# A change to a kernel

A Trainium2 kernel in raw Bass. Each change is traced through the code before it is run; then its result is given, and at the end why.

## The inputs

From the reference program:

~~~python
D_MODEL = 1024
BATCH = 1
SEQ = 512
DEPTH = 2
RET_HEADS = 4
RET_QK_DIM = 128
RET_V_DIM = 256
RET_QK_W = RET_HEADS * RET_QK_DIM
RET_V_W = RET_HEADS * RET_V_DIM
RET_CHUNK = 128
ROPE_BASE = 10000.0
POOL_WINDOWS = (2, 4, 8, 16)
POOL_GROUPS = 4
POOL_GROUP_DIM = D_MODEL // 8
POOL_W = POOL_GROUPS * POOL_GROUP_DIM
N_BRANCH = 2
IN_W = 2 * RET_QK_W + 2 * RET_V_W + POOL_W + N_BRANCH * D_MODEL
IN_SPLITS = (RET_QK_W, 2 * RET_QK_W, 2 * RET_QK_W + RET_V_W, 2 * RET_QK_W + 2 * RET_V_W,
             2 * RET_QK_W + 2 * RET_V_W + POOL_W, 2 * RET_QK_W + 2 * RET_V_W + POOL_W + D_MODEL)
N_EXPERTS = 16
N_GROUPS = 4
EXPERTS_PER_GROUP = N_EXPERTS // N_GROUPS
TOP_K = 2
D_EXPERT = D_MODEL // 2
MOE_BLOCK = 256
EPS = 1e-6
kernel_name = "hybrid_retention_pool_grouped_moe_adaln"
_drawn_inputs = setup_inputs
def setup_inputs(seed: int = 0) -> dict:
    key = jax.random.key(seed)
    ks = jax.random.split(key, 20)
    f32 = jnp.float32
    nrm = lambda k, shape, sc: jax.random.normal(k, shape, f32) * sc
    return {
        "x": nrm(ks[0], (BATCH, SEQ, D_MODEL), 1.0),
        "c": nrm(ks[1], (BATCH, D_MODEL), 1.0),
        "w_ada": nrm(ks[2], (DEPTH, D_MODEL, 6 * D_MODEL), 0.5 * D_MODEL ** -0.5),
        "b_ada": nrm(ks[3], (DEPTH, 6 * D_MODEL), 0.02),
        "norm1_g": 1.0 + nrm(ks[4], (DEPTH, D_MODEL), 0.02),
        "norm2_g": 1.0 + nrm(ks[5], (DEPTH, D_MODEL), 0.02),
        "w_in": nrm(ks[6], (DEPTH, D_MODEL, IN_W), D_MODEL ** -0.5),
        "w_ret_o": nrm(ks[7], (DEPTH, RET_V_W, D_MODEL), RET_V_W ** -0.5),
        "pool_w": nrm(ks[8], (DEPTH, POOL_GROUPS, POOL_GROUP_DIM, POOL_GROUP_DIM), POOL_GROUP_DIM ** -0.5),
        "pool_scale": 1.0 + nrm(ks[9], (DEPTH, POOL_W), 0.1),
        "w_pool_o": nrm(ks[10], (DEPTH, POOL_W, D_MODEL), POOL_W ** -0.5),
        "w_out": nrm(ks[11], (DEPTH, D_MODEL, D_MODEL), D_MODEL ** -0.5),
        "w_router": nrm(ks[12], (D_MODEL, N_EXPERTS), D_MODEL ** -0.5),
        "b_router": nrm(ks[13], (N_EXPERTS,), 0.01),
        "w_e_gate": nrm(ks[14], (DEPTH, N_EXPERTS, D_MODEL, D_EXPERT), D_MODEL ** -0.5),
        "w_e_up": nrm(ks[15], (DEPTH, N_EXPERTS, D_MODEL, D_EXPERT), D_MODEL ** -0.5),
        "w_e_down": nrm(ks[16], (DEPTH, N_EXPERTS, D_EXPERT, D_MODEL), D_EXPERT ** -0.5),
        "final_g": 1.0 + nrm(ks[17], (D_MODEL,), 0.02),
    }
def setup_inputs(seed=0):
    import zlib
    import numpy as np
    out = dict(_drawn_inputs(seed))
    spreads = {}
    factors = {}
    for name, (base, spread) in spreads.items():
        noise = np.random.default_rng([zlib.crc32(name.encode()), seed]).standard_normal(out[name].shape)
        drawn = base * np.exp(spread * noise) if base else spread * noise
        out[name] = __import__('jax').numpy.asarray(drawn.astype(out[name].dtype))
    for name, factor in factors.items():
        out[name] = (out[name] * factor).astype(out[name].dtype)
    return out
~~~

## The kernel

This version passes the check below. Parts that the changes do not touch are left out, as marked.

~~~python
from contextlib import ExitStack
import numpy as np
import concourse.bass as bass
from concourse import mybir
F32 = mybir.dt.float32
F32R = mybir.dt.float32r
I32 = mybir.dt.int32
ALU = mybir.AluOpType
ACT = mybir.ActivationFunctionType
AX = mybir.AxisListType.X
P = 128
D = 1024
T = 512
DEPTH = 2
NT = T // P
HEADS = 4
DK = 128
DV = 256
WINDOWS = (2, 4, 8, 16)
NE = 16
NG = 4
EPS = 1e-6
CAP = 128
LEVELS = T // CAP
NOV = 2 * T // CAP - 1
NSLOT = (NE + NOV) * CAP
GROUPS = [("q", 4), ("k", 4), ("v0", 4), ("v1", 4), ("u", 4), ("g0", 4), ("g1", 4), ("ap0", 4), ("P0", 2),
# ... lines 28 to 33 left out
MIX = sum(n for _, n in GROUPS)
EXP = 12
PROD = MIX + EXP * NE
NADA = 12
ADA_PIECES = 4
RAW_SLOTS = 8
W_SLOTS = 4
PRE = 4 * ADA_PIECES
RAW_MIX = MIX + NADA * ADA_PIECES
# ... lines 43 to 53 left out
STREAM = layer_stream()
RAW_OF_W = {s[1]: r for r, s in enumerate(STREAM) if s[0] == "w"}
# ... lines 56 to 112 left out
def build(nc, w, x_in, c_in, consts, rotary, ada_rows, pool_w, pool_scale, final_g, out):
# ... lines 114 to 116 left out
    y_rows = nc.dram_tensor("y_rows", (NSLOT, D), F32, kind="Internal").ap()
    with ExitStack() as ctx:
        def sem(name):
            return ctx.enter_context(nc.semaphore(name))
        at = (nc.sbuf_base + 63) // 64 * 64
# ... lines 122 to 125 left out
        def sb(name, shape, dtype, offset):
            return nc.alloc_sbuf_tensor_at(name, shape, dtype, offset=offset)
# ... lines 128 to 130 left out
        hT_hi = sb("hT_hi", [P, 8, T], F32R, region(16))
        hT_lo = sb("hT_lo", [P, 8, T], F32R, region(16))
        A = region(32)
# ... lines 134 to 138 left out
        yT_lo = sb("yT_lo", [P, 8, T], F32R, A + 16384)
        xg = sb("xg", [P, 2, D], F32, A)
        xgT_hi = sb("xgT_hi", [P, 2, D], F32R, A + 8192)
        xgT_lo = sb("xgT_lo", [P, 2, D], F32R, A + 16384)
# ... lines 143 to 149 stand in the diff
        o_w = sb("o_w", [P, 1024], F32, A + 12288)
        o_sig = sb("o_sig", [P, 2, 256], F32, A + 16384)
        o_hid = sb("o_hid", [P, 512], F32, A + 18432)
        o_hidT = sb("o_hidT", [P, 4, P], F32, A + 20480)
        hot = sb("hot", [P, 2, NT, P], F32, A + 24576)
        B = region(16)
        y = sb("y", [P, NT, D], F32, B)
# ... lines 157 to 162 stand in the diff
        rope = sb("rope", [P, 2, NT, DK], F32, C)
        u = sb("u", [P, NT, 512], F32, C)
        mixT = sb("mixT", [P, 4, T], F32, C + 8192)
# ... lines 166 to 171 left out
        h_nat = sb("h_nat", [P, 2, D], F32, Dr)
        sig_ret = sb("sig_ret", [P, NT, 512], F32, Dr)
        shift_row = sb("shift_row", [P, D], F32, region(4))
        scale_row = sb("scale_row", [P, D], F32, region(4))
        gate_row = sb("gate_row", [P, D], F32, region(4))
# ... lines 177 to 179 left out
        tmp = sb("tmp", [P, 2, 512], F32, region(4))
        const = sb("const", [P, NCONST], F32, region((NCONST * 4 + 1023) // 1024))
        pw = sb("pw", [P, 4, P], F32, region(2))
        def small(name, n, dtype=F32):
            return sb(name, [P, n], dtype, region(((n * 4 + 63) // 64) * 64 / 1024))
        router_at = A + 8192
        def router_small(name, n):
            nonlocal router_at
            router_at += (n * 4 + 63) // 64 * 64
            return sb(name, [P, n], F32, router_at - (n * 4 + 63) // 64 * 64)
        pscale = small("pscale", 4)
        cond = small("cond", 8)
        cond_raw = small("cond_raw", 8)
        wr_hi = small("wr_hi", 8 * NE, F32R)
        wr_lo = small("wr_lo", 8 * NE, F32R)
        y_ss = small("y_ss", 16)
        y_std = small("y_std", 16)
        y_rs = small("y_rs", 16)
# ... lines 198 to 203 stand in the diff
        s4b = router_small("s4b", 16)
        rt = router_small("rt", 64)
        pairs = router_small("pairs", 96)
        r1 = router_small("r1", 4)
        top = router_small("top", 8)
        wts = small("wts", 8)
# ... lines 210 to 213 left out
        ovn = router_small("ovn", 16)
# ... lines 215 to 222 left out
        ov_base = small("ov_base", 1)
        slot_i = small("slot_i", 8, I32)
        idx = small("idx", 16, I32)
        ov_range = small("ov_range", 2, I32)
        ov_expert = small("ov_expert", NOV, I32)
        o_idx = small("o_idx", 1, I32)
        idx_next = small("idx_next", 2, I32)
        assert at <= 229344, at
        def k(name):
            o, n = CONST_AT[name]
            return const[:, o:o + n]
        ps = ctx.enter_context(nc.psum_tensor("ps", [P, 8, 512], F32))
        ident = k("ident")
# ... lines 236 to 238 left out
        w_used = sem("w_used")
# ... lines 240 to 243 left out
        unit_free = sem("unit_free")
# ... lines 245 to 249 left out
        x_std_ready = sem("x_std_ready")
        h_ready = sem("h_ready")
# ... lines 252 to 263 left out
        x_added = sem("x_added")
        x_final = sem("x_final")
        ada_mac = sem("ada_mac")
        ada_sum = sem("ada_sum")
        ada_row_ready = sem("ada_row_ready")
        ada_add_landed = sem("ada_add_landed")
        mod_stored = [sem(f"mod_stored{i}") for i in range(2)]
        x_saved = sem("x_saved")
        x_back = sem("x_back")
        rope_landed = sem("rope_landed")
        pw_landed = sem("pw_landed")
# ... lines 275 to 280 stand in the diff
        chosen_ready = sem("chosen_ready")
        pos_ready = sem("pos_ready")
        hot_ready = sem("hot_ready")
        idx_sum = sem("idx_sum")
        idx_ready = sem("idx_ready")
# ... lines 286 to 290 left out
        hid_ready = sem("hid_ready")
        hidT_ready = sem("hidT_ready")
# ... lines 293 to 300 stand in the diff
        ov_y = sem("ov_y")
        norm_done = sem("norm_done")
# ... lines 303 to 314 left out
        def unit_value(l, name, n):
            return l * NUNIT + (UNIT0[name] + n + 1)
        OV_STEPS = 22
        FILLS = 16 * -(-NOV * CAP // T)
        def apart(eng):
            eng.sem_inc(steps, 1)
# ... lines 321 to 327 left out
        def overflow_blocks(eng, l):
            apart(eng)
            start = eng.value_load(ov_range[0:1, 0:1], min_val=0, max_val=DEPTH * NOV)
            count = eng.value_load(ov_range[0:1, 1:2], min_val=0, max_val=NOV)
            return start, count
# ... lines 333 to 339 stand in the diff
            act.activation(cond[:], cond_raw[:], ACT.Sigmoid).then_inc(cond_sig, 1)
            def hi(l, q, r):
# ... lines 342 to 352 stand in the diff
                act.activation(dst, ps[:, bank].rearrange("p (a b) -> p a b", a=4) if len(dst.shape) == 3 else ps[:, bank],
                               ACT.Copy, scale=scale).then_inc(unit_hi, 1)
            def transposed_hi(l, name, dst, tiles, quads):
                n = 0
                for t in tiles:
                    for j in quads:
                        unit_hi_half(l, name, n, dst[:, 4 * j:4 * j + 4, t * P:(t + 1) * P])
                        n += 1
            def retention_head(l, h):
                for n in range(3):
                    i = 3 * h + n
                    act.wait_ge(kv_used, l * 12 + (i + 1 + 2))
                    act.activation(state[:, n], kv_sum[:, n], ACT.Copy, scale=GAMMA_C[h]).then_inc(state_ready, 1)
                for n in range(NT):
                    act.wait_ge(y_read, l * 16 + (4 * h + n + 1 + 2))
                    act.activation(y_sq[:], y[:, n, h * DV:(h + 1) * DV], ACT.Square,
                                   accum_out=y_ss[:, 4 * h + n:4 * h + n + 1])
# ... lines 370 to 373 left out
            def head_deviations(l, pair):
                act.activation(y_std[:, 8 * pair:8 * pair + 8], y_ss[:, 8 * pair:8 * pair + 8], ACT.Sqrt,
                               bias=k("eps"), scale=1.0 / DV).then_inc(y_std_ready, 1)
# ... lines 377 to 381 left out
            def read_group(l, g):
                name = NAMES[g]
                for t in range(NT):
                    if name in ("v0", "v1"):
                        half = int(name[1])
# ... lines 387 to 424 left out
            def expert(l, e, odd, last):
                E = l * NE + e
                q0 = l * PROD + e * EXP
# ... lines 428 to 436 left out
                def hidT(half):
                    act.wait_ge(hidT_ready, E * 2 + (half + 1))
                    act.activation(hidT_hi[:, 256 * half:256 * half + 256], ps[:, 6 + half, 0:256],
                                   ACT.Copy).then_inc(hidT_hi_ready, 1)
# ... lines 441 to 452 left out
                if not last:
                    hi_e(12)
                    hi_e(13)
# ... lines 456 to 476 stand in the diff
                        if LAST[NAMES[g]] == q:
                            read_group(l, g)
# ... lines 479 to 489 stand in the diff
                apart(act)
                with act.Fori(0, NE // 2 - 1) as j:
                    expert(l, j * 2, 0, False)
# ... lines 493 to 499 stand in the diff
                    with act.Fori(0, count) as slot:
                        b = slot + before
                        act.wait_ge(ov_step, b * OV_STEPS + 13)
                        for half in range(2):
# ... lines 504 to 518 stand in the diff
            v.sem_inc(y_read, 2)
            v.sem_inc(gated, 2)
# ... lines 521 to 528 left out
            v.sem_inc(x_final, NT)
            def lo(l, q, r):
                v.wait_ge(w_hi_ready, l * PROD + (q + 1))
                v.tensor_tensor(w_lo[:, q % W_SLOTS], raw[:, r % RAW_SLOTS], w_hi[:, q % W_SLOTS],
                                ALU.subtract).then_inc(raw_used, 1)
# ... lines 534 to 547 left out
            def ada_finish(a_all, scale):
# ... lines 549 to 554 left out
                one.then_inc(ada_row_ready, 1)
            for a in range(4):
# ... lines 557 to 559 left out
                             4 * a)
# ... lines 561 to 576 stand in the diff
                    if t >= 1:
                        for j in range(2):
                            unit_lo_half(l, name, 2 * (t - 1) + j, hT_hi, hT_lo, t - 1, j)
                for j in range(2):
                    unit_lo_half(l, name, 2 * (NT - 1) + j, hT_hi, hT_lo, NT - 1, j)
            def unit_lo_half(l, name, n, dst_hi, dst_lo, t, j):
# ... lines 583 to 585 left out
                v.tensor_tensor(dst_lo[where], ps[:, bank].rearrange("p (a b) -> p a b", a=4), dst_hi[where],
                                ALU.subtract).then_inc(unit_free, 1)
            def acc_wait(l, g, t):
                if t < 3:
                    v.wait_ge(acc_ready, l * (3 * NGROUP) + (3 * g + t + 1))
                else:
                    v.wait_ge(w_used, w_done(l, LAST[NAMES[g]]))
# ... lines 593 to 719 left out
            def route_tokens(l):
                lg3 = lg[:].rearrange("p (t e) -> p t e", e=NE)
# ... lines 722 to 733 left out
                def tt(dst, a, b, op):
                    one = v.tensor_tensor(dst, a, b, op)
                    v.drain()
                    return one
                def first_largest(dst3, src3, biggest, n, rev):
                    tt(dst3, src3, wide(biggest, n), ALU.is_equal)
                    tt(dst3, dst3, rev.unsqueeze(1).broadcast_to([P, NT, n]), ALU.mult)
                    v.tensor_reduce(r1[:], dst3, AX, ALU.max)
# ... lines 742 to 748 stand in the diff
                v.tensor_tensor(lg3, lg3, wide(r1[:]), ALU.subtract).then_inc(max_off, 1)
                v.wait_ge(exp_done, l + 1)
                v.tensor_reduce(r1[:], pr3, AX, ALU.add)
# ... lines 752 to 776 left out
                v.tensor_tensor(chosen[:], hot1[:], hot2[:], ALU.add).then_inc(chosen_ready, 1)
# ... lines 778 to 781 left out
                v.tensor_tensor(wts[:, 0:4], top[:, 0:4], r1[:], ALU.mult)
                v.tensor_tensor(wts[:, 4:8], top[:, 4:8], r1[:], ALU.mult)
# ... lines 784 to 796 stand in the diff
                    v.drain()
                for j in range(2):
# ... lines 799 to 804 stand in the diff
                v.drain()
# ... lines 806 to 830 left out
                tt(rt3, rt3, k("ecap").unsqueeze(1).broadcast_to([P, NT, NE]), ALU.add)
                tt(pos3, rt3, pos3, ALU.add)
                for j in range(2):
# ... lines 834 to 844 stand in the diff
                    cols = slice(512 * j, 512 * j + 512)
                    v.tensor_tensor(xgT_lo[:, slot, cols], ps[:, 4 + j], xgT_hi[:, slot, cols],
                                    ALU.subtract).then_inc(xgT_lo_ready, 1)
            def expert(l, e, odd, last):
                E = l * NE + e
                q0 = l * PROD + e * EXP
                def lo_e(n):
                    r = 12 * odd + n
                    v.wait_ge(w_hi_ready, q0 + (MIX + n + 1))
                    v.tensor_tensor(w_lo[:, n % W_SLOTS], raw[:, r % RAW_SLOTS], w_hi[:, n % W_SLOTS],
                                    ALU.subtract).then_inc(raw_used, 1)
                def hidden(half):
                    v.wait_ge(act_sig, E * 2 + (half + 1))
# ... lines 858 to 860 left out
                    v.tensor_tensor(hid[:, 256 * half:256 * half + 256], s, ps[:, half, 256:512],
                                    ALU.mult).then_inc(hid_ready, 1)
                def hidT(half):
                    v.wait_ge(hidT_hi_ready, E * 2 + (half + 1))
                    cols = slice(256 * half, 256 * half + 256)
# ... lines 866 to 879 left out
                if not last:
                    lo_e(12)
                    lo_e(13)
# ... lines 883 to 892 stand in the diff
                        if LAST[NAMES[g]] == q:
                            read_group(l, g)
                            misc(l, NAMES[g])
# ... lines 896 to 906 stand in the diff
                    expert(l, j * 2 + 1, 1, False)
                expert(l, NE - 2, 0, False)
                expert(l, NE - 1, 1, True)
                before, count = overflow_blocks(v, l)
                with v.If(count > 0):
                    v.wait_ge(w_used, l * PROD + (PROD + W_SLOTS))
                    apart(v)
                    with v.Fori(0, count) as slot:
# ... lines 915 to 920 left out
                        v.tensor_scalar(ov_base[:], ov_base[:], float(CAP), None, ALU.add).then_inc(ov_step, 1)
                        v.wait_ge(ov_step, b * OV_STEPS + 2)
                        v.tensor_copy(o_idx[:], ps[:, 6, 0:1]).then_inc(ov_step, 1)
                        v.wait_ge(ov_step, b * OV_STEPS + 4)
                        v.tensor_copy(o_xT[:, 0:4], ps[:, 4].rearrange("p (a b) -> p a b", a=4))
                        v.tensor_copy(o_xT[:, 4:8], ps[:, 5].rearrange("p (a b) -> p a b", a=4)).then_inc(ov_step, 1)
                        v.wait_ge(ov_step, b * OV_STEPS + 14)
# ... lines 928 to 930 left out
                        for half in range(2):
                            one = v.tensor_tensor(o_hid[:, 256 * half:256 * half + 256], o_sig[:, half],
                                                  ps[:, half, 256:512], ALU.mult)
                        one.then_inc(ov_step, 1)
# ... lines 935 to 959 stand in the diff
        def _(pe):
            pe.sem_inc(w_used, W_SLOTS)
            pe.sem_inc(xgT_ready, 2)
            pe.wait_ge(consts_landed, 16)
            def three_passes(dst, a_hi, a_lo, b_hi, b_lo, start, stop):
                pe.matmul(dst, a_lo, b_hi, start=start, stop=False)
                pe.matmul(dst, a_hi, b_lo, start=False, stop=False)
                return pe.matmul(dst, a_hi, b_hi, start=False, stop=stop)
            def group(l, g):
# ... lines 969 to 974 left out
                for j in range(n):
# ... lines 976 to 978 left out
                    for t in range(NT):
                        if j == 0:
                            pe.wait_ge(acc_free, l * (4 * NGROUP) + (4 * g + t + 1))
                        for i in range(2):
                            cols = slice(t * P, (t + 1) * P)
                            w_cols = slice(512 * i, 512 * i + 512)
                            mm = three_passes(ps[:, t], left_hi[:, 2 * j + i, cols], left_lo[:, 2 * j + i, cols],
                                              w_hi[:, s, w_cols], w_lo[:, s, w_cols],
                                              j == 0 and i == 0, j == n - 1 and i == 1)
                        if j == n - 1 and t < 3:
                            mm.then_inc(acc_ready, 1)
                    mm.then_inc(w_used, 1)
            def unit(l, name, n):
                pe.wait_ge(unit_free, l * NUNIT + (UNIT0[name] + n + 1))
                return ps[:, 4 + (UNIT0[name] + n) % 2]
            def units_done(l, name):
                n = UNITS[name]
                pe.wait_ge(unit_free, l * NUNIT + (UNIT0[name] + n + 2))
            def transposes(l, name, n, src):
                bank = unit(l, name, n)
# ... lines 999 to 1010 stand in the diff
                        cols = slice(n * P, (n + 1) * P)
                        one = pe.matmul(ps[:, 4 + h % 2, cols], kT[:, h, cols], qT[:, h, cols], start=True, stop=True)
# ... lines 1013 to 1099 left out
            def expert(l, e, odd, last):
                E = l * NE + e
                q0 = l * PROD + e * EXP
# ... lines 1103 to 1105 left out
                def gate_up(n):
                    half, j = n // 4, n % 4
# ... lines 1108 to 1110 left out
                    for i in range(2):
                        a = slice((2 * j + i) * P, (2 * j + i + 1) * P)
                        b = slice(512 * i, 512 * i + 512)
                        mm = three_passes(ps[:, half], xgT_hi[:, odd, a], xgT_lo[:, odd, a], w_hi[:, n % W_SLOTS, b],
                                          w_lo[:, n % W_SLOTS, b], j == 0 and i == 0, j == 3 and i == 1)
                    mm.then_inc(w_used, 1)
                def down(n):
# ... lines 1118 to 1123 left out
                    for i in range(2):
                        a = slice(j * P, (j + 1) * P)
                        b = slice(512 * i, 512 * i + 512)
                        mm = three_passes(ps[:, 2 + i], hidT_hi[:, a], hidT_lo[:, a], w_hi[:, n % W_SLOTS, b],
                                          w_lo[:, n % W_SLOTS, b], j == 0, j == 3)
                    mm.then_inc(w_used, 1)
                def hidden_transposes(half):
                    pe.wait_ge(hid_ready, E * 2 + (half + 1))
# ... lines 1132 to 1146 left out
                down(11)
            for a in range(4):
# ... lines 1149 to 1171 stand in the diff
                                  chosen[:, NE * s:NE * s + NE], start=s == 0, stop=s == t)
                for s in range(NT):
# ... lines 1174 to 1180 left out
                one.then_inc(idx_sum, 1)
                pe.wait_ge(acc_free, acc_value(l, NGROUP - 1, NT - 1))
                gathered_transposes(l * NE, 0)
                apart(pe)
                with pe.Fori(0, NE // 2 - 1) as j:
                    expert(l, j * 2, 0, False)
# ... lines 1187 to 1192 stand in the diff
                    apart(pe)
                    with pe.Fori(0, count) as slot:
                        b = slot + before
                        pe.wait_ge(ov_step, b * OV_STEPS + 1)
                        for n in range(8):
                            one = pe.matmul(ps[:, 6, 0:1], o_hot[:, n], k("tokid")[:, n % NT:n % NT + 1], start=n == 0, stop=n == 7)
                        one.then_inc(ov_step, 1)
                        pe.wait_ge(ov_x, b * 16 + 16)
                        pe.wait_ge(ov_step, b * OV_STEPS + 3)
                        for i in range(8):
                            one = pe.transpose(ps[:, 4 + i // 4, (i % 4) * P:(i % 4 + 1) * P], o_x[:, i * P:(i + 1) * P], ident)
                        one.then_inc(ov_step, 1)
                        pe.wait_ge(ov_step, b * OV_STEPS + 5)
                        for n in range(EXP):
                            if n == 8:
                                pe.wait_ge(ov_step, b * OV_STEPS + 15)
# ... lines 1209 to 1213 left out
                            for i in range(2):
                                piece = o_w[:, 512 * i:512 * i + 512]
                                if n < 8:
                                    mm = pe.matmul(ps[:, n // 4], o_xT[:, 2 * (n % 4) + i], piece,
                                                   start=n % 4 == 0 and i == 0, stop=n % 4 == 3 and i == 1)
                                else:
                                    mm = pe.matmul(ps[:, 2 + i], o_hidT[:, n - 8], piece, start=n == 8, stop=n == 11)
# ... lines 1221 to 1223 left out
        def _(pool):
# ... lines 1225 to 1233 left out
            for a in range(4):
                if a:
                    pool.wait_ge(ada_row_ready, a)
# ... lines 1237 to 1239 left out
            def broadcast_rows(dst, first, semaphore):
                src = mod[bass.ds(first, 2)].rearrange("a n -> (a n)").unsqueeze(0).broadcast_to([P, D])
                pool.dma_start(dst[:], src).then_inc(semaphore, 16)
            def expert(l, e, odd, last):
                E = l * NE + e
                if not last:
# ... lines 1246 to 1249 left out
                    pool.indirect_dma_start(xg[:, 1 - odd], None, h_rows,
                                            bass.IndirectOffsetOnAxis(ap=idx_next[:, 1 - odd:2 - odd], axis=0)
                                            ).then_inc(gathered[1 - odd], 16)
                pool.wait_ge(y_copied, E + 2)
# ... lines 1254 to 1266 stand in the diff
                pool.wait_ge(h_ready, l * 8 + 4)
                pool.wait_ge(x_saved, l * 16 + 16)
                apart(pool)
# ... lines 1270 to 1275 left out
                for a in range(NADA):
                    a_all = l * NADA + (4 + a)
                    pool.wait_ge(ada_row_ready, a_all)
# ... lines 1279 to 1281 left out
                    if a == 1:
                        for p in range(2):
                            pool.wait_ge(mod_stored[p], l * 96 + 48)
                        apart(pool)
                        broadcast_rows(gate_row, l * NADA + 4, gate_landed)
                    if a == 5:
                        for p in range(2):
                            pool.wait_ge(mod_stored[p], l * 96 + 80)
# ... lines 1290 to 1295 left out
                pool.wait_ge(x_added, l * 8 + 8)
                for p in range(2):
                    pool.wait_ge(mod_stored[p], l * 96 + 96)
                apart(pool)
                broadcast_rows(gate_row, l * NADA + 10, gate_landed)
                for t in range(NT):
# ... lines 1302 to 1307 stand in the diff
                apart(pool)
                pool.indirect_dma_start(xg[:, 0], None, h_rows, bass.IndirectOffsetOnAxis(ap=idx[:, 0:1], axis=0)
# ... lines 1310 to 1315 left out
                expert(l, NE - 1, 1, True)
                for p in range(2):
# ... lines 1318 to 1323 stand in the diff
                    with pool.Fori(0, count) as slot:
                        b = slot + before
                        e = pool.value_load(ov_expert[0:1, bass.ds(slot, 1)], min_val=0, max_val=NE - 1)
                        pool.wait_ge(ov_step, b * OV_STEPS + 3)
# ... lines 1328 to 1330 left out
                        for n in range(EXP):
                            pool.wait_ge(ov_step, b * OV_STEPS + (5 + n if n < 8 else 17 + n - 8))
# ... lines 1333 to 1335 left out
                        pool.wait_ge(ov_step, b * OV_STEPS + OV_STEPS)
                        apart(pool)
                        pool.dma_start(y_rows[bass.ds(slot * CAP + NE * CAP, CAP)], o_y[0:CAP]).then_inc(ov_y, 16)
                        pool.wait_ge(ov_y, b * 16 + 16)
# ... lines 1340 to 1352 stand in the diff
                apart(pool)
                pool.dma_start(out[t * P:(t + 1) * P], x[:, t]).then_inc(out_stored, 16)
            pool.wait_ge(out_stored, 16 * NT)
            for p in range(2):
                pool.wait_ge(mod_stored[p], 8 * (4 + DEPTH * NADA))
def weight_stream(w_ada, w_in, w_ret_o, w_pool_o, w_out, w_gate, w_up, w_down):
# ... lines 1359 to 1367 left out
    for l in range(DEPTH):
# ... lines 1369 to 1380 left out
        for e in range(NE):
            for half in range(2):
                cols = slice(256 * half, 256 * half + 256)
# ... lines 1384 to 1433 left out
~~~

## The check

Each version is built for the chip and then run in the instruction-level simulator with its race detector on. The run must end, and the outputs must be finite and agree with the reference within bounds. A version can fail by a data race, a semaphore race, a deadlock, NaN or inf, wrong values, a read of memory that it has not written, or a refusal by the build. The simulator fills memory that was never written with NaN and refuses most reads of bytes that still belong to an earlier tile.

## Change 1, to the kernel above

~~~diff
--- before.py
+++ after.py
@@ -143,7 +143,7 @@
         hid = sb("hid", [P, 512], F32, A + 24576)
         hidT_hi = sb("hidT_hi", [P, 512], F32R, A + 26624)
         hidT_lo = sb("hidT_lo", [P, 512], F32R, A + 28672)
-        y_pair = sb("y_pair", [P, 2, 2, D], F32, A)
+        y_pair = sb("y_pair", [P, NT, 2, D], F32, A)
         o_hot = sb("o_hot", [P, 8, P], F32, A)
         o_x = sb("o_x", [P, D], F32, A + 4096)
         o_xT = sb("o_xT", [P, 8, P], F32, A + 8192)
@@ -157,6 +157,7 @@
         ypT_hi = sb("ypT_hi", [P, 4, T], F32R, B)
         ypT_lo = sb("ypT_lo", [P, 4, T], F32R, B + 8192)
         y_out = sb("y_out", [P, 2, D], F32, B)
+        squares = sb("squares", [P, D], F32, B)
         o_y = sb("o_y", [P, D], F32, B + 8192)
         C = region(16)
         x = sb("x", [P, NT, D], F32, C)
@@ -198,6 +199,7 @@
         x_ss = small("x_ss", 4)
         x_std = small("x_std", 4)
         x_rs = small("x_rs", 4)
+        lgT = router_small("lgT", T)
         lg = router_small("lg", 64)
         probs = router_small("probs", 64)
         s4 = router_small("s4", 16)
@@ -275,6 +277,8 @@
         norm_rows = sem("norm_rows")
         gate_landed = sem("gate_landed")
         row_stored = [sem(f"row_stored{i}") for i in range(2)]
+        logitsT_ready = sem("logitsT_ready")
+        logitsT_copied = sem("logitsT_copied")
         logits_ready = sem("logits_ready")
         max_off = sem("max_off")
         exp_done = sem("exp_done")
@@ -293,8 +297,8 @@
         hidT_hi_ready = sem("hidT_hi_ready")
         hidT_lo_ready = sem("hidT_lo_ready")
         y_copied = sem("y_copied")
-        pair_in = [[sem(f"pair_in{i}{j}") for j in range(2)] for i in range(2)]
-        pair_scaled = sem("pair_scaled")
+        slots_ready = sem("slots_ready")
+        pair_in = [sem(f"pair_in{i}") for i in range(NT)]
         ov_step = sem("ov_step")
         ov_w = sem("ov_w")
         ov_x = sem("ov_x")
@@ -333,7 +337,6 @@
         @block.scalar
         def _(act):
             act.sem_inc(state_ready, 3)
-            act.sem_inc(y_copied, 1)
             act.wait_ge(consts_landed, 16)
             act.activation(wr_hi[:], k("wr"), ACT.Copy).then_inc(wr_hi_ready, 1)
             act.wait_ge(c_landed, 16)
@@ -342,11 +345,11 @@
                 act.wait_ge(landed[r % RAW_SLOTS], land_value(l, r))
                 act.wait_ge(w_used, l * PROD + (q + 1))
                 act.activation(w_hi[:, q % W_SLOTS], raw[:, r % RAW_SLOTS], ACT.Copy).then_inc(w_hi_ready, 1)
-            def row_deviations(l, which):
-                for t in range(NT):
-                    act.activation(h_nat[:, t % 2], x[:, t], ACT.Square, accum_out=x_ss[:, t:t + 1])
-                    act.drain()
-                act.activation(x_std[:], x_ss[:], ACT.Sqrt, bias=k("eps"), scale=1.0 / D).then_inc(x_std_ready, 1)
+            def row_deviations(t):
+                act.activation(squares[:], x[:, t], ACT.Square, accum_out=x_ss[:, t:t + 1])
+                act.drain()
+                act.activation(x_std[:, t:t + 1], x_ss[:, t:t + 1], ACT.Sqrt, bias=k("eps"),
+                               scale=1.0 / D).then_inc(x_std_ready, 1)
             def unit_hi_half(l, name, n, dst, scale=1.0):
                 act.wait_ge(unit_ready, unit_value(l, name, n))
                 bank = 4 + (UNIT0[name] + n) % 2
@@ -456,21 +459,17 @@
                     gathered_hi(E + 1, 1 - odd)
                     hi_e(14)
                     hi_e(15)
-                act.wait_ge(w_used, q0 + (MIX + EXP + W_SLOTS))
-                act.wait_ge(row_stored[odd], l * 160 + (e - odd) * 8 + 32)
-                for half in range(2):
-                    one = act.activation(y_out[:, odd, 512 * half:512 * half + 512], ps[:, 2 + half], ACT.Copy)
-                one.then_inc(y_copied, 1)
             def gathered_hi(E, slot):
                 for j in range(2):
                     act.wait_ge(xgT_ready, E * 2 + (j + 1 + 2))
                     act.activation(xgT_hi[:, slot, 512 * j:512 * j + 512], ps[:, 4 + j], ACT.Copy).then_inc(xgT_hi_ready, 1)
+            for q in range(W_SLOTS):
+                hi(0, q, RAW_OF_W[q])
             apart(act)
             with act.Fori(0, DEPTH) as l:
-                for q in range(W_SLOTS):
-                    hi(l, q, RAW_OF_W[q])
-                act.wait_ge(x_final, l * NT + NT)
-                row_deviations(l, 0)
+                for t in range(NT):
+                    act.wait_ge(x_final, l * NT + (t + 1))
+                    row_deviations(t)
                 transposed_hi(l, "h1", hT_hi, range(NT), range(2))
                 for q in range(MIX):
                     for g in range(NGROUP):
@@ -479,11 +478,14 @@
                             misc(l, NAMES[g])
                     if q + W_SLOTS < MIX:
                         hi(l, q + W_SLOTS, RAW_OF_W[q + W_SLOTS])
+                for t in range(NT):
+                    act.wait_ge(x_added, l * 8 + (4 + t + 1))
+                    row_deviations(t)
+                transposed_hi(l, "h2", hT_hi, range(NT), range(2))
+                act.wait_ge(logitsT_ready, l + 1)
+                act.activation(lgT[0:NE], ps[0:NE, 6], ACT.Copy).then_inc(logitsT_copied, 1)
                 for q in range(W_SLOTS):
                     hi(l, MIX + q, RAW_MIX + q)
-                act.wait_ge(x_added, l * 8 + 8)
-                row_deviations(l, 1)
-                transposed_hi(l, "h2", hT_hi, range(NT), range(2))
                 act.wait_ge(max_off, l + 1)
                 act.activation(probs[:], lg[:], ACT.Exp).then_inc(exp_done, 1)
                 gathered_hi(l * NE, 0)
@@ -493,7 +495,7 @@
                     expert(l, j * 2 + 1, 1, False)
                 expert(l, NE - 2, 0, False)
                 expert(l, NE - 1, 1, True)
-                act.wait_ge(idx_ready, l + 1)
+                act.wait_ge(slots_ready, l + 1)
                 before, count = overflow_blocks(act, l)
                 with act.If(count > 0):
                     apart(act)
@@ -504,15 +506,17 @@
                             one = act.activation(o_sig[:, half], ps[:, half, 0:256], ACT.Sigmoid)
                         one.then_inc(ov_step, 1)
                 act.nop()
-                for t in range(NT):
-                    act.wait_ge(pair_in[t % 2][0], l * 32 + 16 * (t // 2 + 1))
-                    act.activation(y_pair[:, t % 2, 0], y_pair[:, t % 2, 0], ACT.Copy,
-                                   scale=wts[:, t:t + 1]).then_inc(pair_scaled, 1)
-            act.wait_ge(x_final, DEPTH * NT + NT)
-            row_deviations(0, 0)
+                with act.If(l < DEPTH - 1):
+                    for q in range(W_SLOTS):
+                        hi(l + 1, q, RAW_OF_W[q])
+                act.nop()
+            for t in range(NT):
+                act.wait_ge(x_final, DEPTH * NT + (t + 1))
+                row_deviations(t)
         @block.vector
         def _(v):
             v.sem_inc(raw_used, RAW_SLOTS)
+            v.sem_inc(y_copied, 1)
             v.sem_inc(acc_free, 4)
             v.sem_inc(unit_free, 2)
             v.sem_inc(kv_used, 2)
@@ -561,16 +565,18 @@
                 if a:
                     v.wait_ge(mod_stored[(a - 1) % 2], 16 * ((a - 1) // 2 + 1))
                 ada_finish(a, a >= 2)
+            def inverse_deviation(before, t):
+                v.wait_ge(x_std_ready, before + (t + 1))
+                v.reciprocal(x_rs[:, t:t + 1], x_std[:, t:t + 1])
+                v.drain()
             def modulated_norm(l, which, name):
-                v.wait_ge(x_std_ready, l * 2 + (which + 1))
-                v.reciprocal(x_rs[:], x_std[:])
-                v.drain()
                 v.wait_ge(norm_rows, l * 64 + 32 * (which + 1))
                 for t in range(NT):
                     if t >= 2:
                         v.wait_ge(unit_ready, unit_value(l, name, 2 * (t - 2) + 1))
                         if which == 1:
                             v.wait_ge(row_stored[t % 2], l * 160 + 16)
+                    inverse_deviation(l * 8 + 4 * which, t)
                     v.scalar_tensor_tensor(h_nat[:, t % 2], x[:, t], x_rs[:, t:t + 1], scale_row[:], ALU.mult, ALU.mult)
                     v.drain()
                     v.tensor_tensor(h_nat[:, t % 2], h_nat[:, t % 2], shift_row[:], ALU.add).then_inc(h_ready, 1)
@@ -742,7 +748,7 @@
                     v.drain()
                     tt(dst3, dst3, wide(r1[:], n), ALU.is_equal)
                 v.wait_ge(logits_ready, l + 1)
-                tt(lg3, ps[:, 6, 0:64].rearrange("p (t e) -> p t e", e=NE),
+                tt(lg3, ps[:, 7, 0:64].rearrange("p (t e) -> p t e", e=NE),
                    k("br").unsqueeze(1).broadcast_to([P, NT, NE]), ALU.add)
                 v.tensor_reduce(r1[:], lg3, AX, ALU.max)
                 v.drain()
@@ -784,13 +790,11 @@
                 for j in range(2):
                     v.tensor_tensor(hotid[:, 64 * j:64 * j + 64].rearrange("p (t e) -> p t e", e=NE), hots[j],
                                     wide(k("tokid")), ALU.mult)
+                for q in range(W_SLOTS):
+                    lo(l, MIX + q, RAW_MIX + q)
                 v.wait_ge(pos_ready, l + 1)
                 v.tensor_copy(pos[:], ps[:, 7, 0:64])
-                v.tensor_scalar(ovn[:], ps[:, 7, 64:80], float(CAP), None, ALU.is_gt)
-                v.drain()
-                for level in range(2, LEVELS):
-                    v.scalar_tensor_tensor(ovn[:], ps[:, 7, 64:80], float(level * CAP), ovn[:], ALU.is_gt, ALU.add)
-                    v.drain()
+                v.drain()
                 for j in range(2):
                     tt(rt3, hots[j], pos3, ALU.mult)
                     v.tensor_reduce(posk[:, 4 * j:4 * j + 4], rt3, AX, ALU.add)
@@ -799,6 +803,13 @@
                     for t in range(NT):
                         one = v.tensor_scalar(hot[:, j, t], k("iota"), posk[:, 4 * j + t:4 * j + t + 1], None, ALU.is_equal)
                 one.then_inc(hot_ready, 1)
+                v.wait_ge(idx_sum, l + 1)
+                v.tensor_copy(idx[:], ps[:, 6, 64:80]).then_inc(idx_ready, 1)
+                v.tensor_scalar(ovn[:], ps[:, 7, 64:80], float(CAP), None, ALU.is_gt)
+                v.drain()
+                for level in range(2, LEVELS):
+                    v.scalar_tensor_tensor(ovn[:], ps[:, 7, 64:80], float(level * CAP), ovn[:], ALU.is_gt, ALU.add)
+                    v.drain()
                 v.memset(ovc[:, 0:16], 0.0)
                 v.memset(ovd[:, 0:16], 0.0)
                 v.tensor_copy(ovc[:, 16:32], ovn[:])
@@ -834,11 +845,10 @@
                     tt(rt3, hots[j], pos3, ALU.mult)
                     v.tensor_reduce(slotf[:, 4 * j:4 * j + 4], rt3, AX, ALU.add)
                     v.drain()
+                v.memset(ov_base[:], float(NE * CAP))
                 v.tensor_copy(slot_i[:], slotf[:])
-                v.memset(ov_base[:], float(NE * CAP))
-                v.drain()
-                v.wait_ge(idx_sum, l + 1)
-                v.tensor_copy(idx[:], ps[:, 6, 64:80]).then_inc(idx_ready, 1)
+                v.drain()
+                v.sem_inc(slots_ready, 1)
             def gathered_lo(E, slot):
                 for j in range(2):
                     v.wait_ge(xgT_hi_ready, E * 2 + (j + 1))
@@ -883,10 +893,16 @@
                     gathered_lo(E + 1, 1 - odd)
                     lo_e(14)
                     lo_e(15)
+                v.wait_ge(w_used, q0 + (MIX + EXP + W_SLOTS))
+                v.wait_ge(row_stored[odd], l * 160 + (e - odd) * 8 + 32)
+                for half in range(2):
+                    cols = slice(512 * half, 512 * half + 512)
+                    one = v.tensor_tensor(y_out[:, odd, cols], ps[:, 2 + half], gate_row[:, cols], ALU.mult)
+                one.then_inc(y_copied, 1)
+            for q in range(W_SLOTS):
+                lo(0, q, RAW_OF_W[q])
             apart(v)
             with v.Fori(0, DEPTH) as l:
-                for q in range(W_SLOTS):
-                    lo(l, q, RAW_OF_W[q])
                 modulated_norm(l, 0, "h1")
                 for q in range(MIX):
                     for g in range(NGROUP):
@@ -896,11 +912,10 @@
                             ada_step(l, g)
                     if q + W_SLOTS < MIX:
                         lo(l, q + W_SLOTS, RAW_OF_W[q + W_SLOTS])
-                for q in range(W_SLOTS):
-                    lo(l, MIX + q, RAW_MIX + q)
                 modulated_norm(l, 1, "h2")
                 route_tokens(l)
                 gathered_lo(l * NE, 0)
+                v.wait_ge(gate_landed, l * 32 + 32)
                 apart(v)
                 with v.Fori(0, NE // 2 - 1) as j:
                     expert(l, j * 2, 0, False)
@@ -935,25 +950,23 @@
                         v.wait_ge(ov_step, b * OV_STEPS + 16)
                         v.tensor_copy(o_hidT[:], ps[:, 6].rearrange("p (a b) -> p a b", a=4)).then_inc(ov_step, 1)
                         v.wait_ge(ov_step, b * OV_STEPS + 21)
-                        v.tensor_copy(o_y[:, 0:512], ps[:, 2])
-                        v.tensor_copy(o_y[:, 512:1024], ps[:, 3]).then_inc(ov_step, 1)
+                        v.tensor_tensor(o_y[:, 0:512], ps[:, 2], gate_row[:, 0:512], ALU.mult)
+                        v.tensor_tensor(o_y[:, 512:1024], ps[:, 3], gate_row[:, 512:1024], ALU.mult).then_inc(ov_step, 1)
                         v.drain()
                 v.nop()
-                v.wait_ge(gate_landed, l * 32 + 32)
+                with v.If(l < DEPTH - 1):
+                    for q in range(W_SLOTS):
+                        lo(l + 1, q, RAW_OF_W[q])
+                v.nop()
                 for t in range(NT):
-                    v.wait_ge(pair_in[t % 2][1], l * 32 + 16 * (t // 2 + 1))
-                    v.wait_ge(pair_scaled, l * NT + (t + 1))
-                    s = y_pair[:, t % 2, 0]
-                    v.scalar_tensor_tensor(s, y_pair[:, t % 2, 1], wts[:, 4 + t:5 + t], s, ALU.mult, ALU.add)
+                    v.wait_ge(pair_in[t], l * 32 + 32)
+                    v.scalar_tensor_tensor(x[:, t], y_pair[:, t, 0], wts[:, t:t + 1], x[:, t], ALU.mult, ALU.add)
                     v.drain()
-                    v.tensor_tensor(s, s, gate_row[:], ALU.mult)
-                    v.drain()
-                    v.tensor_tensor(x[:, t], x[:, t], s, ALU.add).then_inc(x_final, 1)
-            v.wait_ge(x_std_ready, DEPTH * 2 + 1)
-            v.reciprocal(x_rs[:], x_std[:])
-            v.drain()
-            v.wait_ge(norm_rows, DEPTH * 64 + 16)
+                    v.scalar_tensor_tensor(x[:, t], y_pair[:, t, 1], wts[:, 4 + t:5 + t], x[:, t], ALU.mult,
+                                           ALU.add).then_inc(x_final, 1)
+            v.wait_ge(norm_rows, DEPTH * 64 + 48)
             for t in range(NT):
+                inverse_deviation(DEPTH * 8, t)
                 v.scalar_tensor_tensor(x[:, t], x[:, t], x_rs[:, t:t + 1], scale_row[:], ALU.mult,
                                        ALU.mult).then_inc(norm_done, 1)
         @block.tensor
@@ -999,12 +1012,10 @@
                 for i in range(4):
                     one = pe.transpose(bank[:, i * P:(i + 1) * P], src[:, i * P:(i + 1) * P], ident)
                 one.then_inc(unit_ready, 1)
-            def norm_transposes(l, which, name):
-                for t in range(NT):
-                    pe.wait_ge(h_ready, l * 8 + (4 * which + t + 1))
-                    for j in range(2):
-                        transposes(l, name, 2 * t + j, h_nat[:, t % 2, 512 * j:512 * j + 512])
-                units_done(l, name)
+            def norm_transposes(l, which, name, t):
+                pe.wait_ge(h_ready, l * 8 + (4 * which + t + 1))
+                for j in range(2):
+                    transposes(l, name, 2 * t + j, h_nat[:, t % 2, 512 * j:512 * j + 512])
             def retention_pair(l, h0):
                 def score(h):
                     for n in range(NT):
@@ -1149,23 +1160,31 @@
                 ada_reduce(a)
             apart(pe)
             with pe.Fori(0, DEPTH) as l:
-                norm_transposes(l, 0, "h1")
+                for t in range(NT):
+                    norm_transposes(l, 0, "h1", t)
+                units_done(l, "h1")
                 pe.wait_ge(y_copied, l * NE + 1)
                 for g in range(NGROUP):
                     group(l, g)
                     misc(l, NAMES[g])
                     if 1 <= g <= NADA:
                         ada_reduce(l * NADA + (4 + g - 1))
-                norm_transposes(l, 1, "h2")
+                for half in range(2):
+                    for t in ((0, 1, 2), (3,))[half]:
+                        norm_transposes(l, 1, "h2", t)
+                    pe.wait_ge(unit_free, unit_value(l, "h2", 4 * half + 3) + 2)
+                    cols = slice(256 * half, 256 * half + 256)
+                    for i in range(8):
+                        e = slice(NE * i, NE * i + NE)
+                        mm = three_passes(ps[0:NE, 6, cols], wr_hi[:, e], wr_lo[:, e], hT_hi[:, i, cols], hT_lo[:, i, cols],
+                                          i == 0, i == 7)
+                mm.then_inc(logitsT_ready, 1)
+                pe.wait_ge(logitsT_copied, l + 1)
+                pe.wait_ge(ada_row_ready, l * NADA + (4 + NADA))
                 for t in range(NT):
-                    for i in range(8):
-                        cols = slice(t * P, (t + 1) * P)
-                        e = slice(NE * i, NE * i + NE)
-                        mm = three_passes(ps[:, 6, NE * t:NE * t + NE], hT_hi[:, i, cols], hT_lo[:, i, cols],
-                                          wr_hi[:, e], wr_lo[:, e], i == 0, i == 7)
-                mm.then_inc(logits_ready, 1)
+                    one = pe.transpose(ps[:, 7, NE * t:NE * t + NE], lgT[0:NE, t * P:(t + 1) * P], ident[0:NE, 0:NE])
+                one.then_inc(logits_ready, 1)
                 pe.wait_ge(chosen_ready, l + 1)
-                pe.wait_ge(ada_row_ready, l * NADA + (4 + NADA))
                 for t in range(NT):
                     for s in range(t + 1):
                         pe.matmul(ps[:, 7, NE * t:NE * t + NE], k("ones") if s < t else k("before"),
@@ -1187,6 +1206,7 @@
                     expert(l, j * 2 + 1, 1, False)
                 expert(l, NE - 2, 0, False)
                 expert(l, NE - 1, 1, True)
+                pe.wait_ge(slots_ready, l + 1)
                 before, count = overflow_blocks(pe, l)
                 with pe.If(count > 0):
                     pe.wait_ge(y_copied, l * NE + (NE + 1))
@@ -1254,13 +1274,13 @@
                 apart(pool)
                 pool.dma_start(y_rows[bass.ds(e * CAP, CAP)], y_out[0:CAP, odd]).then_inc(row_stored[odd], 16)
             apart(pool)
+            for p in range(2):
+                pool.wait_ge(mod_stored[p], 32)
+            broadcast_rows(shift_row, 0, norm_rows)
+            broadcast_rows(scale_row, 2, norm_rows)
             with pool.Fori(0, DEPTH) as l:
                 pool.wait_ge(x_final, l * NT + NT)
-                for p in range(2):
-                    pool.wait_ge(mod_stored[p], l * 96 + 32)
                 apart(pool)
-                broadcast_rows(shift_row, l * NADA, norm_rows)
-                broadcast_rows(scale_row, l * NADA + 2, norm_rows)
                 pool.dma_start(x_state, x[:].rearrange("p t d -> p (t d)")).then_inc(x_saved, 16)
                 pool.dma_start(pw[:].rearrange("p g d -> p (g d)"), pool_w[bass.ds(l, 1)].rearrange("o p n -> (o p) n")).then_inc(pw_landed, 16)
                 pool.dma_start(pscale[:], pool_scale[bass.ds(l, 1)].rearrange("o p n -> (o p) n")).then_inc(pw_landed, 16)
@@ -1302,6 +1322,8 @@
                     pool.wait_ge(h_ready, l * 8 + (4 + t + 1))
                     apart(pool)
                     pool.dma_start(h_rows[t * P:(t + 1) * P], h_nat[:, t % 2]).then_inc(row_stored[t % 2], 16)
+                broadcast_rows(shift_row, l * NADA + NADA, norm_rows)
+                broadcast_rows(scale_row, l * NADA + (NADA + 2), norm_rows)
                 for p in range(2):
                     pool.wait_ge(row_stored[p], l * 160 + 32)
                 pool.wait_ge(idx_ready, l + 1)
@@ -1318,6 +1340,7 @@
                     pool.wait_ge(row_stored[p], l * 160 + 160)
                 pool.wait_ge(y_filled, l * FILLS + FILLS)
                 apart(pool)
+                pool.wait_ge(slots_ready, l + 1)
                 before, count = overflow_blocks(pool, l)
                 with pool.If(count > 0):
                     apart(pool)
@@ -1340,13 +1363,11 @@
                 apart(pool)
                 pool.nop()
                 for t in range(NT):
-                    if t >= 2:
-                        pool.wait_ge(x_final, l * NT + (NT + t - 1))
-                    apart(pool)
                     for j in range(2):
-                        pool.indirect_dma_start(y_pair[:, t % 2, j], None, y_rows,
+                        pool.indirect_dma_start(y_pair[:, t, j], None, y_rows,
                                                 bass.IndirectOffsetOnAxis(ap=slot_i[:, 4 * j + t:4 * j + t + 1], axis=0)
-                                                ).then_inc(pair_in[t % 2][j], 16)
+                                                ).then_inc(pair_in[t], 16)
+            pool.wait_ge(norm_rows, DEPTH * 64 + 32)
             pool.dma_start(scale_row[:], final_g.broadcast_to([P, D])).then_inc(norm_rows, 16)
             for t in range(NT):
                 pool.wait_ge(norm_done, t + 1)
~~~

### Trace

1. The diff in order.
   - `y_pair` grows to `[P, NT, 2, D]`, 32 KiB at A. `squares` (4 KiB) sits at B, over `y_out[:, 0]`.
   - `lgT` (2048 B) becomes the first `router_small` before `lg`.
   - New semaphores are `logitsT_ready`, `logitsT_copied`, `slots_ready` and four `pair_in`. `pair_scaled` goes.
   - Scalar: per-tile `row_deviations`, the `lgT` copy from bank 6, first four `hi` moved before the loop and to the layer end. The y_out copy and pair scaling are removed.
   - Vector: per-tile reciprocal, logits from bank 7, `lo` inside routing, `idx` with `idx_ready` moved ahead of the overflow arithmetic, `slots_ready` at its end, y_out times `gate_row`, a new final combine.
   - Tensor: transposed logits in bank 6, transposes into bank 7, a `slots_ready` wait.
   - Pool: row broadcasts moved, `slots_ready` wait, eight gathers without the `x_final` wait.

2. `y_pair` covers A to A+32768. Could a gather hit live bytes? Pool issues the gathers after `pool.wait_ge(row_stored[p], l * 160 + 160)`, which needs every y_out written, which needs the last expert's `w_used`. With overflow, `pool.wait_ge(ov_y, b * 16 + 16)` follows the last o_ use. Pool also waited `slots_ready` before reading `slot_i`. The bytes are dead by then.

3. `squares` at B in the middle of a layer: ypT_hi may still be read by TensorE. The write waits `x_added` at `l * 8 + (4 + t + 1)`, which comes from later accumulations, and MATMULs complete in program order. At the layer end it waits `x_final`, behind pair gathers that pool issues after all y_out stores. Ordered.

4. x_std counts: layer 0 first norm waits 0+1..4, second 4+1..4, layer 1 starts at 8, the final norm at 16+1..4. Scalar adds one per tile, eight per layer. The counts match.

5. norm_rows: 32 before the loop meets `l * 64 + 32 * (which + 1)` at l=0, which=0. The second pair, if the unprinted lines still add 32, gives 64. The moved pair adds 32 after `h_ready` reaches l*8+8, when shift_row and scale_row have been read. After two layers the value is 160 = `DEPTH * 64 + 32`, and the final row gives 176 = `DEPTH * 64 + 48`. For l=1 the rows read are 24..27; the ada loop's last `a_all` is 12+4+11 = 27, so they are written, and `mod_stored` at 96 for that layer was waited.

6. Logits: bank 6, partitions 0..15, columns 0..255 then 256..511. The second half's start clears bits of a bank whose first half is already complete, so the sums stand. Half 0 waits `unit_value(l, "h2", 3) + 2`: two initial counts plus four units, tiles 0 and 1, which are columns 0..255. Half 1 waits unit 7, all eight. Scalar copies bank 6 to `lgT[0:NE]`, and TensorE waits `logitsT_copied` before reading it. Bank 7 keeps the `ada_row_ready` wait, moved earlier. Operands are legal: 16 partitions, fp32 identity 16x16.

7. Could the moved `hi` deadlock? Scalar waits `logitsT_ready` before `hi(l, MIX + q, ...)`; TensorE needs only hT_hi and hT_lo there, already queued on Scalar and Vector. Vector's `lo` comes after `chosen_ready`, and Scalar reaches those `hi` without Vector's later work. No cycle shows.

8. Gate: Vector waits `gate_landed` at l*32+32 before the experts, then multiplies both y_out and o_y. The next layer's gate_row load follows Vector's ada rows in that layer. The combine adds wts0·y0 + wts1·y1 to x, equal to the old form.

9. Now the moved `idx_ready`. Formerly it was the last line of `route_tokens`, after `tt(rt3, hots[j], pos3, ALU.mult)`. Now `v.tensor_copy(idx[:], ps[:, 6, 64:80]).then_inc(idx_ready, 1)` precedes `v.tensor_scalar(ovn[:], ...)`, the ovc/ovd memsets, `tt(rt3, rt3, k("ecap")...)`, `tt(pos3, rt3, pos3, ...)` and the slot reductions. Where are those buffers? `router_at = A + 8192`, which is also `xgT_hi = sb("xgT_hi", [P, 2, D], F32R, A + 8192)`.

10. Bytes from A+8192: lgT 0..2048, lg 2048..2304, probs 2304..2560, s4 2560..2624, s4b 2624..2688, rt 2688..2944. xgT_hi slot 0 is 0..4096, its j=1 half 2048..4096. So rt lies wholly in the second half that `gathered_hi(l * NE, 0)` writes. Without lgT rt would start at 640, still in slot 0, so the shift alone is harmless; the moved release matters.

11. Does anything hold Scalar back? The chain is: `pool.wait_ge(idx_ready, l + 1)`, the gather into `xg[:, 0]`, TensorE's `gathered_transposes(l * NE, 0)` after `acc_free`, then `act.wait_ge(xgT_ready, E * 2 + (j + 1 + 2))` and `act.activation(xgT_hi[:, slot, 512 * j:...], ...)`. At l=0, E=0 the waits are 3 and 4. Scalar's previous wait on Vector is `max_off`, much earlier. `slots_ready`, the only new release at the end of the chain, is waited by Scalar, TensorE and Pool only after all experts.

12. Could an unprinted line close it? The body of `gathered_transposes` and lines 806 to 830 are left out. They are unchanged, so they cannot name `slots_ready`. No printed increment stands between the moved `idx_ready` and `v.sem_inc(slots_ready, 1)`. Vector's own `gathered_lo` comes after the chain, but it only orders Vector after Scalar's write through `xgT_hi_ready`.

13. Hence Scalar's write of xgT_hi slot 0 and Vector's later writes and reads of rt are unordered. The engines run independently, so nothing but relative speed separates them: a gather of about 2 µs and four transposes against some twenty small drained operations. If Scalar wins, slots and weights are corrupt as well.

14. Remaining: `wts`, `slot_i`, `idx` and `ov_range` are `small`, outside A, so they survive. y_copied's initial one moves to Vector with its later increments; TensorE's counts are unchanged.

15. The forecast is a data race on A+8192..12288 at the first layer's expert start: Scalar's first xgT_hi fill against Vector's overflow and slot arithmetic in the router scratch. Wrong values would be a consequence, met later. The rest traced clean; the remaining doubt is an unprinted wait in `gathered_transposes`, or that timing keeps the accesses apart.

Verdict before the run: it fails with a data race (chance of passing: 10 in 100).

### Result

The version read memory that it had not written, or went out of bounds.

~~~text
RuntimeError: Attempt to read data for sbuf tensor rt_117 (id: 74) accessed memory that's potentially conflicting with
  - xgT_hi_61 (line 127, 
~~~

## Trying a fix

Steps 10 and 13 found this. The message, cut after `xgT_hi_61 (line 127,`, names `rt_117` as the tensor being read and `xgT_hi_61` as the conflicting one. The repair makes Scalar wait for `slots_ready` before its first fill, keeping the early `idx_ready` and gather.

~~~diff
--- before.py
+++ after.py
@@ -489,4 +489,5 @@
                 act.wait_ge(max_off, l + 1)
                 act.activation(probs[:], lg[:], ACT.Exp).then_inc(exp_done, 1)
+                act.wait_ge(slots_ready, l + 1)
                 gathered_hi(l * NE, 0)
                 apart(act)
~~~

Vector raises `slots_ready` after a drain that follows its last `rt` and `slotf` accesses in `route_tokens`, so the first `xgT_hi` write now comes after them; later fills follow in Scalar's order. Before that point Vector needs only `exp_done` and the four `hi`, which Scalar issues earlier, so no deadlock shows. The count stays `l + 1`, no space is added, and the later wait is merely redundant. A second fault hidden behind this early stop remains the main risk. Chance of passing: 77 in 100.

The patched version passed the check.

The run confirms that the wait lets the check pass; the patched version was not run on a chip. It cures the fault and gives up only the overlap of Scalar's first fill with the slot arithmetic; the gather and the transposes stay early. By the printed order a `slots_ready` wait before `gathered_transposes(l * NE, 0)` would also do; that was not run. "Vector needs only `exp_done` and the four `hi`" is false: `logits_ready` follows `pe.wait_ge(logitsT_copied, l + 1)`, and that copy is Scalar's too.

## Why change 1 failed

Where two engines use tensors that share bytes, semaphore waits, directly or through other engines, have to order the last use of the shared bytes through one tensor before their first write through the other. Before the change `idx_ready` was the last line of `route_tokens` and gave that order. A chip is exposed too: the Trainium skill's architecture page calls unsynchronised concurrent access a real hazard.

The trace in hindsight. Steps 9 to 13 reach the cause. Step 15 is wrong: it forecasts a data race and puts any consequence "later". It assumed that the race detector speaks first. Step 13 left open "If Scalar wins", yet the check as printed also refuses a read of bytes that still belong to an earlier tile, and `rt` is written and then read several times in the exposed stretch.

Step 13 also counts "four transposes"; the j=1 half that covers `rt` ends at column 1024, which is eight 128-column transposes. Its claim that weights would be corrupt is also false: both `wts` writes stand before the moved `idx_ready`, so only the slot values are exposed.

Step 5 closes on a false count. At l=0 `mod_stored` at 96 is six stores on each semaphore, rows 0 to 11, while the moved broadcasts read rows 12 to 15; at l=1 it covers 0 to 23 against rows 24 to 27. That wait does not order them. The patched version keeps these lines and passed; what orders them is not settled by the printed lines.

To carry over. When a semaphore increment is moved earlier, list every buffer the same engine still uses after it. Compare its bytes with what the released engines write and, where the engine still writes it, with what they read. For an unordered overlap on scratch that is written and then read, weigh the refused read as well as the race report.
